# A change to a kernel

A Trainium2 kernel in raw Bass. Each change is traced through the code before it is run; then its result is given, and at the end why.

## The inputs

From the reference program:

~~~python
D_MODEL = 1024
BATCH = 1
SEQ = 256
DEPTH = 2
CHUNK = 64
RMS_EPS = 1e-6
CONV_WIDTH = D_MODEL // 2
SHORT_CONV_K = 3
SB_HEADS = 8
SB_HEAD_DIM = 64
SB_WIDTH = SB_HEADS * SB_HEAD_DIM
Q_BLOCK = 128
EVEN_PROJ = 3 * CONV_WIDTH + 3 * SB_WIDTH
EVEN_MIX = CONV_WIDTH + SB_WIDTH
D_INNER = 2 * D_MODEL
SSM_HEAD_DIM = 64
SSM_HEADS = D_INNER // SSM_HEAD_DIM
SSM_GROUPS = 8
SSM_HPG = SSM_HEADS // SSM_GROUPS
SSM_STATE = 128
SSM_CONV_K = 4
SSM_CONV_DIM = D_INNER + 2 * SSM_GROUPS * SSM_STATE
ODD_PROJ = D_INNER + SSM_CONV_DIM + SSM_HEADS
N_EXPERT_GROUPS = 4
EXPERTS_PER_GROUP = 8
N_EXPERTS = N_EXPERT_GROUPS * EXPERTS_PER_GROUP
TOP_K_EXPERT = 2
EXPERT_FF = 512
MOE_BLOCK = 256
kernel_name = 'hybrid_conv_stickbreak_ssd_hmoe'
~~~

The reference program's inputs, by name, type and shape:

~~~text
x: float32 [1, 256, 1024]
even_w_in: float32 [1, 1024, 3072]
even_conv_w: float32 [1, 3, 512]
even_w_out: float32 [1, 1024, 1024]
odd_in_proj: float32 [1, 1024, 6176]
odd_conv_w: float32 [1, 4, 4096]
odd_conv_b: float32 [1, 4096]
odd_dt_bias: float32 [1, 32]
odd_a_log: float32 [1, 32]
odd_d_skip: float32 [1, 32]
odd_norm_w: float32 [1, 2048]
odd_out_proj: float32 [1, 2048, 1024]
norm_mix: float32 [2, 1024]
norm_ffn: float32 [2, 1024]
router_g_w: float32 [2, 1024, 4]
router_g_b: float32 [2, 4]
router_e_w: float32 [2, 4, 1024, 8]
router_e_b: float32 [2, 4, 8]
expert_w_gate: float32 [2, 32, 1024, 512]
expert_w_up: float32 [2, 32, 1024, 512]
expert_w_down: float32 [2, 32, 512, 1024]
final_norm: float32 [1024]
~~~

## The kernel

This version passes the check below. Parts that the changes do not touch are left out, as marked.

~~~python
from contextlib import ExitStack
import concourse.bass as bass
from concourse import mybir
F32 = mybir.dt.float32
BF16 = mybir.dt.bfloat16
I32 = mybir.dt.int32
ALU = mybir.AluOpType
ACT = mybir.ActivationFunctionType
AX = mybir.AxisListType.X
P = 128
D = 1024
KC = D // P
TT = 2
SEQ = TT * P
# ... lines 15 to 18 left out
HEADS = 32
XB0, BB0, CB0 = 2048, 4096, 5120
DT0 = 6144
NE = 32
NG = 4
EPG = 8
FF = 512
QUAD = 4
CAP = 32
LOOP = range(2, 7)
SLOT = [0, 1, 2, 0, 1, 2, 0, 1] + [2, 0, 1, 0] * len(LOOP) + [1, 2, 0, 1]
DSLOT = [0, 1, 2, 3, 4, 0, 1, 2] + [4, 0, 1, 2] * len(LOOP) + [4, 0, 1, 3]
# ... lines 31 to 35 left out
LISTED = 8
FAR = 1000
OV_AT = 27
# ... lines 39 to 44 stand in the diff
EPS = 1e-6
BIG = 1.0e30
STEEP = 2.0 ** 80
APART = 2.0 ** 120
ds = bass.ds
PARAMS = (("conv", P), ("vec", 60), ("dskip", HEADS // 2), ("nffn", 2 * KC), ("rbias", 2 * (NG + NE)),
          ("wr", 2 * KC * (NG + NE + 1)), ("dtb", HEADS), ("alog", HEADS), ("wdt", KC * HEADS))
def uses(slots, s, n):
    return slots[:n].count(s)
def gu_loads(l, e):
    s = SLOT[e]
    n = uses(SLOT, s, e + 1)
    pieces = ((5, 3) if n == 1 else (6, 5))[s] if s < 2 else (3, 1)[l]
    earlier = uses(SLOT, s, NE) + (6, 5, 3)[s] if l else 0
# ... lines 59 to 69 left out
x_in0 x_in1 x_in2 x_in3 x_tok0 x_tok1 par_in fnorm_in out_stored
consts_pool
c0_in c1_in c2_in wo_in
gu_in0 gu_in1 gu_in2 dn_in0 dn_in1 dn_in2 dn_in3 dn_in3b dn_in4
dve_chain act_chain pool_chain ovf_chain
z_abs x_sq x_row x_hnt wr_done
sq_part ssq  tok_t hs_done res_in gu_res cnt_done ss_done ss_copied ss_t row_done row_copied hn_in raw_in bc0_norm
wv_in0 wv_in0b wv_in0c wv_in0d wv_in1 wqk_in0 wqk_in0b wqk_in1 wcg_in wout_in
v_done v_copied qk_done qk_copied gch_done hid_copied ch_done conv_done gb_done gb_used eo
sum_sq mean_sq rstd h_part y_ready
z_done z_copied z_log att_in att_exp att_t att_copied av_done av_copied oproj
dt_pre dt_ln dt_a cum_done cum_used alog_exp
z1_done z1_exp z1_silu x1_done x1_tap x1_conv x1_exp x1_silu bc_done bc_tap bc_conv bc_exp bc_silu
# ... lines 83 to 88 stand in the diff
def trunk_program(nc, x, x_cols, e_v, e_qk, e_ch, e_gb, e_out, o_z, o_x, o_bc, o_out, params_in,
                  expert_w_in, expert_w_down, final_norm, out):
    with ExitStack() as ctx:
# ... lines 92 to 95 left out
        S = {n: ctx.enter_context(nc.semaphore(n)) for n in SEMS}
# ... lines 97 to 100 left out
        def chunks(first, n):
            return front[:, NORM + CHUNK * first:NORM + CHUNK * (first + n)]
# ... lines 103 to 106 left out
        hsq = hs[:, :, :, :].rearrange("p t k m -> p (t k m)").rearrange("p (k s) -> p k s", k=KC)
        hnT = sb("hnT", [P, KC, SEQ])
        w_gu = [chunks(1, 4), chunks(5, 4)]
        w_dn = [sb(f"w_dn{s}", [P, FF // P, D]) for s in range(2)]
        w_dn4 = sb("w_dn4", [P, FF // P, D])
        w_x = sb("w_x", [P, 4, 2 * D])
# ... lines 113 to 130 left out
        esum = sb("esum", [P, NG + NE + 1])
# ... lines 132 to 141 left out
        def param(name):
            first = sum(n for _, n in PARAMS[:[a for a, _ in PARAMS].index(name)])
# ... lines 144 to 148 left out
        wdt = param("wdt").rearrange("p (k n) -> p k n", k=KC)
# ... lines 150 to 156 left out
        XDN = ARENA - FF // P * D
# ... lines 158 to 160 left out
        dn_rows = [[w_dn[i][:, j, :] for j in range(FF // P)] for i in range(3)]
        dn_rows.append([hn_flat[:, 0:D], hn_flat[:, D:], arena[:, DN3:DN3 + D], arena[:, DN3 + D:XDN]])
        dn_rows.append([w_dn4[:, j, :] for j in range(FF // P)])
        dn3_parts = [a.rearrange("p (j n) -> p j n", n=D) for a in (hn_flat, arena[:, DN3:XDN])]
# ... lines 165 to 200 left out
        raw = arena[:, 0:KC * SEQ].rearrange("p (k s) -> p k s", k=KC)
        dsR = sq[0:HEADS + 1, 0, :]
        ms, rg, rt = take(SEQ), take(SEQ), take(SEQ)
        csT = rt[0:HEADS, :]
        dtv, dta, csn = (take(TT, HEADS) for _ in range(3))
        w0 = take(HEADS)
# ... lines 207 to 210 left out
        PG = take(2 * SEQ, rows=NE)
        quad_slots = take(TT, QUAD * CAP)
        xs = take(KC, QUAD * CAP)
        o_iota = take(NE)
        yq = take(QUAD, 256)
# ... lines 216 to 221 stand in the diff
        o_slot = take(1)
        ov_first = take(OV_LIST)
        ov_cum, ov_ids, ov_base = take(NE), take(OV_LIST), take(OV_LIST)
        o_eg, o_hT = o_prod[:, 0, :], o_prod[:, 1, :]
# ... lines 226 to 231 left out
        def take_route(*shape, rows=P):
# ... lines 233 to 235 left out
            v = arena[0:rows, first_used[0]:first_used[0] + n]
# ... lines 237 to 240 left out
        lg = lower[:, 0:TT * (NG + NE)].rearrange("p (t e) -> p t e", t=TT)
# ... lines 242 to 249 left out
        def norm_parts():
            return [(t, i) for t in range(TT) for i in range(2)]
        sums = st[:, 0:4, :].rearrange("p a t -> p (a t)").rearrange("p (t a) -> p t a", t=TT)
        fnorm = w_x[:, 1, 0:D]
        y_out = w_c[0][:, :, :, :].rearrange("p k a b -> p (k a b)").rearrange("p (t d) -> p t d", t=TT)
        acc = ps("acc", [P, 4, 512])
        pa, pb, wa, wb = (ps(n, [P, 512]) for n in ("pa", "pb", "wa", "wb"))
        BANKS = [pa, pb, wa, wb]
        TOK = [pa, pb, wa, pa]
        pa2, pb2 = (b[:, :].rearrange("p (a b) -> p a b", a=2) for b in (pa, pb))
        def sums_of(t, i):
            return acc[:, 2 * i:2 * i + 2, SEQ * t:SEQ * t + SEQ]
        xz = [(pb, pa)[g % 2] for g in range(ODD_UNITS)]
        bcs = [pb if g and g % 2 == 0 else pa for g in range(ODD_UNITS)]
        xz2, bcs2 = ([b[:, :].rearrange("p (a b) -> p a b", a=2) for b in banks] for banks in (xz, bcs))
        B_ps = pb
        o_B = pa
        XG = pb[:, :].rearrange("p (k s) -> p k s", k=KC // 2)
        XG2 = wa[:, :].rearrange("p (k s) -> p k s", k=KC // 2)
# ... lines 269 to 274 stand in the diff
        cs_d = nc.dram_tensor("cs_rows", (HEADS, SEQ), F32, kind="Internal").ap()
        block = ctx.enter_context(nc.Block())
        @block.sync
        def _(sp_):
# ... lines 279 to 294 left out
            def expert_part(l, e, part, after=None, which=None, half=None):
                if after is not None:
                    sp_.wait_ge(S["dn_done" if part == 2 else "gu_done"], after + 1)
# ... lines 298 to 301 left out
                w = (expert_w_in, None, expert_w_down)[part][l, ds(e if which is None else which, 1), :, :]
# ... lines 303 to 307 left out
                s, rows = DSLOT[e], w.rearrange("a (p j) n -> p (a j) n", p=P)
                if s == 4:
                    sp_.dma_start(w_dn4[:, :, :], rows).then_inc(S["dn_in4"], 16)
# ... lines 311 to 319 stand in the diff
                                      ).then_inc((S["dn_in3"], S["dn_in3b"])[i], 16)
            def rows_in(l, e, dst, k0, k1, sem):
                sp_.dma_start(dst, expert_w_in[l, e][:, 2 * FF * k0:2 * FF * k1]).then_inc(S[sem], 16)
            def late_rows(l, e, k0, k1, sem):
                rows_in(l, e, (late3, late4)[e - 3][:, 2 * FF * k0:2 * FF * k1], k0, k1, sem)
            def half_page(l, e, half):
                k0, k1 = KC // 2 * half, KC // 2 * half + KC // 2
                s = SLOT[e]
                rows_in(l, e, w_gu[s][:, 2 * FF * k0:2 * FF * k1], k0, k1, ("gu_in0", "gu_in1", "gu_in2")[s])
            def overflow_weights(l):
# ... lines 330 to 332 left out
                with sp_.If(k0 < k1):
                    sp_.wait_ge(S["dn_done"], NE * l + OV_AT + 1)
# ... lines 335 to 347 left out
            def expert_stream(l):
# ... lines 349 to 352 left out
                for n, (e, k0, k1) in enumerate(((3, 4, 5), (3, 5, 6), (3, 6, 8), (4, 0, 1), (4, 2, 4), (4, 4, 6), (4, 6, 8))):
# ... lines 354 to 356 left out
                for e in range(PRE, NE - 2):
                    which = expert_at(l, e)
                    for part in (2, 0):
                        expert_part(l, e, part, NE * l + previous(DSLOT if part == 2 else SLOT, e), which)
# ... lines 361 to 368 left out
            def late_params():
                sp_.dma_start(params[:, :], params_in).then_inc(S["par_in"], 16)
            for n in range(KC // 2):
                c = slice(NORM + 2 * SEQ * n if n else 0, NORM + 2 * SEQ * (n + 1))
                sp_.dma_start(front[:, c], x_cols[:, c]).then_inc(S[("x_in0", "x_in1", "x_in2", "x_in3")[n]], 16)
                half, k = divmod(2 * n, KC // 2)
                sp_.dma_start(we_v[:, 0, 2 * n:2 * n + 2, :], e_v[0, half][:, k:k + 2, :]
                              ).then_inc(S[("wv_in0", "wv_in0b", "wv_in0c", "wv_in0d")[n]], 16)
# ... lines 377 to 380 left out
            for half in range(2):
                k = slice(KC // 2 * half, KC // 2 * half + KC // 2)
                sp_.dma_start(we_v[:, 1, k, :], e_v[1, half]).then_inc(S["wv_in1"], 16)
# ... lines 384 to 460 left out
            sp_.wait_ge(S["dn_in3b"], 2 * uses(DSLOT, 3, NE) * 16)
            sp_.dma_start(fnorm, final_norm.partition_broadcast(P)).then_inc(S["fnorm_in"], 16)
            for t, i, sem, n in ((0, 0, "sum_sq", 5), (0, 1, "y_ready", 3), (1, 0, "sum_sq", 6), (1, 1, "y_ready", 4)):
# ... lines 464 to 501 left out
        def _(act):
            chain = Chain(act, S["act_chain"])
            def af(*a, **k):
                return nc.scalar.activation(*a, **k)
# ... lines 506 to 511 left out
            def route_squares(l):
                for n, (k0, k1) in enumerate(PIECES):
                    act.wait_ge(S["h_part"], 9 * l + n + 1)
                    af(hsq[:, k0:k1, :], resT[:, k0:k1, :], ACT.Square).then_inc(S["sq_part"], 1)
# ... lines 516 to 519 left out
            def tokens(l):
# ... lines 521 to 523 left out
                if l:
                    for half in range(2):
                        act.wait_ge(S["tok_t"], 4 + 2 * half + 2)
# ... lines 527 to 548 left out
            def even_v(i, bank):
# ... lines 550 to 556 left out
                af(vA[:, :, 256 * i:256 * i + 256], bank, ACT.Copy).then_inc(S["v_copied"], 1)
            def even_qk(u, bank):
                act.wait_ge(S["qk_done"], u + 1)
                af(qS[u % 2], bank[:, 0, :], ACT.Copy, scale=HD ** -0.5)
                af(kS[u % 2], bank[:, 1, :], ACT.Copy).then_inc(S["qk_copied"], 1)
            def even_hid(u, bank):
# ... lines 563 to 565 left out
                af(hidS, bank[:, 1, :], ACT.Copy).then_inc(S["hid_copied"], 1)
# ... lines 567 to 582 left out
            def even_attention_out(u):
                act.wait_ge(S["av_done"], u + 1)
                af(mixA[:, EVEN_UNITS + u, :], acc[:, 2 + u % 2, 0:SEQ], ACT.Copy).then_inc(S["av_copied"], 1)
# ... lines 586 to 610 left out
            def outputs_of(l, e):
                q, j = divmod(e, QUAD)
                act.wait_ge(S["dn_done"], NE * l + e + 1)
                if j == 0:
                    act.wait_ge(S["comb_part"], q * 4 + (NE * l + 4))
                for c in range(4):
                    r = slice(32 * c, 32 * c + 32)
                    ins = af(yq[r, (c + j) % 4, :], Y_ps[r, :], ACT.Copy)
                ins.then_inc(S["y_copied"], 1)
            def overflow(k):
                act.wait_ge(S["ov_gu"], k + 1)
                af(o_eg, GU[0][:, 0, :], ACT.Exp, scale=-1.0).then_inc(S["ov_act"], 1)
                act.wait_ge(S["ov_dn"], k + 1)
                af(o_y, Y_ps, ACT.Copy).then_inc(S["ov_act"], 1)
            def output_alone(l, e):
# ... lines 626 to 632 stand in the diff
                act.wait_ge(S["route_d"], l + 1)
                af(ee[:, :, 0:5], dd[:, :, 0:5], ACT.Exp, scale=1.0 / STEEP).then_inc(S["route_e"], 1)
                for e in range(NE):
                    E = NE * l + e
                    if e == 1:
                        act.wait_ge(S["pos_t"], l + 1)
                        af(PG, pb[0:NE, :], ACT.Copy).then_inc(S["pg_done"], 1)
# ... lines 640 to 643 left out
                    if 0 < e <= ALONE:
                        outputs_of(l, e - 1)
                    if e == NE - 3:
                        output_alone(l, e - 1)
                        output_alone(l, e)
                    if e == NE - 1:
                        output_alone(l, e - 1)
# ... lines 651 to 653 left out
                    if e == WIDE + 1:
                        act.wait_ge(S["w_dn"], l + 1)
                        af(o_y, Y_ps, ACT.Copy).then_inc(S["w_act"], 1)
                    if e == OV_AT + 1:
                        act.wait_ge(S["table_done"], l + 1)
                        k0 = act.value_load(table[0:1, l:l + 1], min_val=0, max_val=OV_LIST)
                        k1 = act.value_load(table[0:1, l + 1:l + 2], min_val=0, max_val=OV_LIST)
# ... lines 661 to 667 stand in the diff
                return af(e, e, ACT.Exp, scale=-1.0)
            def odd_z(g):
                act.wait_ge(S["z1_done"], g + 1)
                chain.link(af(ez, xz2[g], ACT.Exp, scale=-1.0))
                sigmoid(ez).then_inc(S["z1_exp"], 1)
            def first_tap(src, tiles):
                for j, tile in enumerate(tiles):
# ... lines 675 to 697 left out
                act.wait_ge(S["seg_done"], g + 1)
                af(decay, decay, ACT.Exp).then_inc(S["decay_done"], 1)
            def odd_rstd(g):
# ... lines 701 to 709 stand in the diff
            act.wait_ge(S["ss_done"], 1)
            af(dsR, wb[0:HEADS + 1, 0:SEQ], ACT.Copy).then_inc(S["ss_copied"], 1)
            act.wait_ge(S["ss_t"], 1)
            row_rstd(token_rows(wa)[:, :, HEADS])
            act.wait_ge(S["par_in"], 16)
# ... lines 715 to 720 left out
            af(rg, wb[:, SEQ:], ACT.Copy).then_inc(S["row_copied"], 1)
            odd_bc_tap(0)
            act.wait_ge(S["cum_done"], 1)
            af(csT[:, :], wa[0:HEADS, 0:SEQ], ACT.Copy).then_inc(S["cs_copied"], 1)
# ... lines 725 to 730 left out
            for g in range(ODD_UNITS):
# ... lines 732 to 739 left out
                if more:
                    odd_bc(g + 1)
# ... lines 742 to 751 stand in the diff
                act.wait_ge(S["y_ready"], t + 1)
                act.wait_ge(S["rstd"], TT + NORMS - 1 + t)
                af(y_out[:, t, 0:512], y_out[:, t, 0:512], ACT.Copy, scale=st[:, 4, t:t + 1]).then_inc(S["sum_sq"], 1)
        @block.vector
        def _(dve):
# ... lines 757 to 765 left out
            def residual_mixer(l):
                def residual(n):
                    k0, k1 = PIECES[n]
                    dve.wait_ge(S["eo"], 5 * l + n + 1)
                    v.tensor_tensor(resT[:, k0:k1, :], resT[:, k0:k1, :],
                                    acc[:, :, :].rearrange("p b (k s) -> p (b k) s", k=2)[:, k0:k1, :], ALU.add
                                    ).then_inc(S["h_part"], 1)
                def add_squares(n, a, m):
                    dve.wait_ge(S["sq_part"], 9 * l + n + 1)
                    if n > 1:
                        dve.wait_ge(S["ssq"], 5 * l + (n - 1 if n < 4 else n))
                    v.tensor_tensor(hsq[:, a, :], hsq[:, a, :], hsq[:, m, :], ALU.add).then_inc(S["ssq"], 1)
                def fold():
                    dve.wait_ge(S["ssq"], 5 * l + 3)
                    v.tensor_tensor(hsq[:, 0, :], hsq[:, 0, :], hsq[:, 1, :], ALU.add).then_inc(S["ssq"], 1)
                residual(0)
                residual(1)
                add_squares(1, slice(0, 2), slice(2, 4))
# ... lines 784 to 786 left out
                if l:
                    residual(4)
                    add_squares(3, slice(0, 2), slice(6, 8))
                    fold()
                else:
                    add_squares(3, slice(0, 2), slice(6, 8))
# ... lines 793 to 810 left out
            v.tensor_scalar(slot_id2[:, :], slot_id[:, :], float(CAP), None, ALU.add).then_inc(S["comb_part"], 4)
# ... lines 812 to 864 left out
            dve.wait_ge(S["par_in"], 16)
# ... lines 866 to 1008 left out
            def gathered(q, l, half):
                dve.wait_ge(S["gath_done"], PARTS * l + FIRST + 2 * (q - 1) + half + 1)
# ... lines 1011 to 1019 left out
            def slot_gates(q, e, l, b):
                dve.wait_ge(S["b_done"], e + (NE * l + 1))
                if b == 0:
                    dve.wait_ge(S["comb_part"], q * 4 + (NE * l + 4))
                link(v.tensor_scalar(G4[b], B_ps[:, 0:SEQ], slot_id[:, :], None, ALU.is_equal))
                v.tensor_tensor(G4[b], G4[b], B_ps[:, SEQ:], ALU.mult).then_inc(S["g4_done"], 1)
# ... lines 1026 to 1041 left out
            def second_product(l):
# ... lines 1043 to 1047 left out
                v.transpose(out=o_hT, in_=every_fourth(o_eg)).then_inc(S["w_vec"], 1)
            def overflow(k, l):
# ... lines 1050 to 1067 left out
                v.transpose(out=o_hT, in_=every_fourth(o_eg)).then_inc(S["ov_vec"], 1)
                assert oc.n == 9
            def moe(l):
                route(l)
                swap_columns(l)
                for e in range(NE):
# ... lines 1074 to 1087 left out
                    if E:
                        dve.wait_ge(S["ht_done"], E)
                    v.tensor_tensor(hb, eg, GU[e % 2][:, 1, :], ALU.mult).then_inc(S["h_done"], 1)
                    dve.wait_ge(S["h_done"], E + 1)
                    if E:
                        dve.wait_ge(S["dn_done"], E - (e == NE - 1))
                    v.transpose(out=o_hT if e == NE - 1 else hT, in_=every_fourth(hb)).then_inc(S["ht_done"], 1)
# ... lines 1095 to 1120 left out
                    if e in (LISTED + 1, LISTED + 2):
                        overflow_pairs(l, e - LISTED - 1)
                    if e == LISTED + 3:
# ... lines 1124 to 1139 stand in the diff
            moe(0)
            dve.wait_ge(S["ss_t"], 1)
            ds2 = wa[:, 0:64 * TT].rearrange("p (t b) -> p t b", t=TT)
            dve.wait_ge(S["rstd"], TT + 2)
            for t in range(TT):
                ins = v.scalar_tensor_tensor(dtv[:, t, :], ds2[:, t, 0:HEADS], st[:, 4, t:t + 1], dtb[:, :],
                                             ALU.mult, ALU.add)
# ... lines 1147 to 1153 stand in the diff
                dve.wait_ge(S["z1_exp"], g + 1)
                v.tensor_tensor(sz, ez, xz2[g], ALU.mult).then_inc(S["z1_silu"], 1)
            def taps(src, tiles):
                for m in (1, 2, 3):
                    for j, tile in enumerate(tiles):
# ... lines 1159 to 1180 left out
            link(v.tensor_tensor(dta, dtv, w0.unsqueeze(1).to_broadcast([P, TT, HEADS]), ALU.mult))
# ... lines 1182 to 1188 left out
            cum = wb[:, 0:TT * HEADS].rearrange("p (t n) -> p t n", t=TT)
# ... lines 1190 to 1192 left out
            def odd_segments(g):
                dve.wait_ge(S["csr_in"], 16 * (g + 1))
                for b, (d, first) in enumerate(((decay0, 0), (decay1, P))):
# ... lines 1196 to 1229 left out
            def odd_mean(g):
                dve.wait_ge(S["yss_done"], g + 1)
                v.tensor_scalar(ms, wb[:, 0:SEQ], 1.0 / 256, EPS, ALU.mult, ALU.add).then_inc(S["yms_done"], 1)
# ... lines 1233 to 1265 left out
            odd_mix(ODD_UNITS - 1)
            raise_diagonal(FAR)
# ... lines 1268 to 1276 stand in the diff
                v.tensor_tensor(y_out[:, t, 0:512].rearrange("p (b n) -> p b n", b=2), sums_of(t, 0),
                                fnorm[:, 0:512].rearrange("p (b n) -> p b n", b=2), ALU.mult
                                ).then_inc(S["y_ready"], 1)
            def normed(t):
                dve.wait_ge(S["rstd"], TT + NORMS - 1 + t)
                v.scalar_tensor_tensor(y_out[:, t, 512:].rearrange("p (b n) -> p b n", b=2), sums_of(t, 1),
# ... lines 1283 to 1292 stand in the diff
            normed(1)
        @block.tensor
        def _(pe):
            mm = nc.tensor.matmul
            def warm(n):
                for i in range(n):
                    mm(pa[:, :], zero_bf[:, :], zero_row, start=True, stop=True, skip_group_check=True)
            def project(dst, w, j, src=hnT):
                for k in range(KC):
                    ins = mm(dst, w[:, k, j, :], src[:, k, :], start=(k == 0), stop=(k == KC - 1))
                return ins
            def logits_of(l, n):
                pe.wait_ge(S["h_part"], 9 * l + n + 1)
                for k in range(*PIECES[n]):
                    for t in range(TT):
                        mm(wb[:, 64 * t:64 * t + NG + NE + 1], resT[:, k, P * t:P * t + P], wr[:, l, k, :],
                           start=(k == 0 and t == 0), stop=False, skip_group_check=True)
            def square_sum(a, last=False):
                for t in range(TT):
                    ins = mm(wb[:, 64 * t:64 * t + NG + NE + 1], a[:, P * t:P * t + P], esum[:, :],
                             start=False, stop=last, skip_group_check=True)
                return ins
            def out_project(m, u):
# ... lines 1316 to 1322 left out
                for n, (k0, k1) in enumerate(PIECES if last else ((0, KC),)):
                    if n == len(PIECES) - 1:
                        pe.wait_ge(S["h_part"], 9 + 3)
                    for k in range(k0, k1):
                        b, i = divmod(k, 2)
                        for j in range(2):
                            ins = mm(acc[:, b, 256 * i:256 * i + 256], w[:, j, 256 * b + P * i:256 * b + P * i + P],
                                     m[:, j, :], start=(u == 0 and i == 0 and j == 0), stop=False, skip_group_check=True)
# ... lines 1331 to 1342 left out
            def even_v(i, bank, between=None):
                if i == 0:
                    for k in range(KC):
                        if k % 2 == 0:
                            pe.wait_ge(S[("wv_in0", "wv_in0b", "wv_in0c", "wv_in0d")[k // 2]], 16)
# ... lines 1348 to 1405 left out
            def even_values(u):
# ... lines 1407 to 1410 left out
                for hh in range(2):
# ... lines 1412 to 1414 left out
                    ins = mm(o[:, P:SEQ], vA[:, 1, c], attT[:, hh, SEQ:], start=False, stop=True,
                             skip_group_check=True)
                ins.then_inc(S["av_done"], 1)
            def even_out():
# ... lines 1419 to 1421 left out
                for n, (k0, k1) in enumerate(PIECES):
                    if n == len(PIECES) - 1:
                        pe.wait_ge(S["h_part"], 3)
# ... lines 1425 to 1469 left out
            def route(l):
                logits_of(l, 4)
                pe.wait_ge(S["sq_part"], 9 * l + 5)
# ... lines 1473 to 1475 left out
                square_sum(hsq[:, 0, :], last=True).then_inc(S["logits"], 1)
                if l:
                    for half in range(2):
                        for t in range(TT):
                            for j in range(4):
                                first = SEQ * t + P * (j % 2)
# ... lines 1482 to 1485 left out
                    for i in range(3):
                        ins = mm(wa[:, :], zero_bf[:, :], zero_row, start=True, stop=True,
                                 skip_group_check=True)
# ... lines 1489 to 1504 left out
                mm(wa[:, 0:2 * NE], upper[:, :], mask.rearrange("p t e -> p (t e)"), start=True, stop=False,
                   skip_group_check=True)
# ... lines 1507 to 1509 left out
                mm(wb[:, 0:NE], ones[:, :], mask[:, 1, :], start=False, stop=True).then_inc(S["cnt_done"], 1)
# ... lines 1511 to 1516 left out
            def rows_of(e, l):
                pe.wait_ge(S["prep_sel"], NE * l + e + 1)
                if l or not isinstance(e, int) or e:
                    pe.wait_ge(S["g4_done"], NE * l + e)
                mm(B_ps[:, :], sel, PG, start=True, stop=True).then_inc(S["b_done"], 1)
            def gather_quad(q, l):
                pe.wait_ge(S["quad_sel"], NE // QUAD * l + q + 1)
                pe.wait_ge(S["g4_done"], QUAD * q + (NE * l - 1))
# ... lines 1525 to 1553 left out
            def gate_up(xb, c0, w, gu, quad_in=None, ks=range(KC), half_sem=None):
                for k in ks:
                    if quad_in is not None and k == 0:
# ... lines 1557 to 1560 left out
                    if half_sem is not None and k in (1, 3, 5):
                        ins.then_inc(half_sem, 1)
                return ins
            def first_gate_up(l):
# ... lines 1565 to 1567 left out
                for part in range(FIRST):
# ... lines 1569 to 1573 left out
                        ins = gate_up(xs, 0, page_of(0), GU[0], ks=(1,))
                    else:
                        ins = gate_up(xs, 0, page_of(0), GU[0], ks=(2 * part, 2 * part + 1))
# ... lines 1577 to 1586 stand in the diff
                        b = (c + turn) % 4
# ... lines 1588 to 1593 stand in the diff
                        half = slice(P * i, P * i + P)
                        a, m = (G4[b][:, half], yq[:, b, :]) if l else (yq[:, b, half], G4[b])
                        ins = mm(acc[:, b, 256 * i:256 * i + 256], a, m, start=False, stop=False, skip_group_check=True)
                    ins.then_inc(S["comb_part"], 1)
            def combine(l, g4, y):
                for i in range(2):
                    for c in range(4):
                        r, half = slice(32 * c, 32 * c + 32), slice(P * i, P * i + P)
                        a, m = (g4[r, half], y[r, :]) if l else (y[r, half], g4[r, :])
                        ins = mm(acc[:, c, 256 * i:256 * i + 256], a, m,
                                 start=False, stop=False, skip_group_check=True, tile_position=(32 * c, 0))
                return ins
            def overflow(k, l):
# ... lines 1607 to 1616 left out
                down(o_hT, dn_rows[OV_DSLOT]).then_inc(S["ov_dn"], 1)
                pe.wait_ge(S["ov_act"], k * 2 + 2)
                combine(l, o_G4, o_y).then_inc(S["ov_done"], 1)
            def second_rows(l):
                pe.wait_ge(S["w_vec"], 3 * l + 1)
                pe.wait_ge(S["ht_done"], NE * l + WIDE - 1)
                mm(o_B[:, :], o_sel, PG, start=True, stop=True)
                pe.wait_ge(S["g4_done"], NE * l + WIDE)
# ... lines 1625 to 1630 left out
            def second_down(l):
                pe.wait_ge(S["y_copied"], NE * l + WIDE + 1)
                pe.wait_ge(S["w_vec"], 3 * l + 3)
                down(o_hT, dn_rows[DSLOT[WIDE]]).then_inc(S["w_dn"], 1)
# ... lines 1635 to 1637 left out
            def sum_alone(l, e):
                pe.wait_ge(S["y_copied"], NE * l + e + 1)
                pe.wait_ge(S["g4_done"], NE * l + e + 1)
                combine(l, G4[e - ALONE], yq[:, e - ALONE, :]).then_inc(S["comb_part"], 1)
            def down_of(l, e):
                s = DSLOT[e]
                loads = uses(DSLOT, s, NE) * l + uses(DSLOT, s, e + 1)
# ... lines 1645 to 1654 stand in the diff
            def middle_quad(l, q):
                for j in range(QUAD):
                    e, first, before = QUAD * q + j, QUAD * LOOP[0] + j, QUAD * LOOP[0] + j - 1
                    s, d = SLOT[first], DSLOT[before]
                    each = SLOT[QUAD * LOOP[0]:QUAD * LOOP[0] + QUAD].count(s)
                    pe.wait_ge((S["gu_in0"], S["gu_in1"], S["gu_in2"])[s],
                               16 * each * q + 16 * (gu_loads(l, first) - each * LOOP[0]))
                    gate_up(xs, CAP * j, gu_cols(s), GU[j % 2],
                            2 * q + (PARTS * l + FIRST) if j == 0 else None).then_inc(S["gu_done"], 1)
                    loads = uses(DSLOT, d, NE) * l + uses(DSLOT, d, before + 1) - LOOP[0]
                    pe.wait_ge((S["dn_in0"], S["dn_in1"], S["dn_in2"], S["dn_in3"], S["dn_in4"])[d], 16 * q + 16 * loads)
                    pe.wait_ge(S["ht_done"], QUAD * q + (NE * l + j))
                    pe.wait_ge(S["y_copied"], QUAD * q + (NE * l + j - 1))
                    down(hT, dn_rows[d], turn=(j - 1) % QUAD).then_inc(S["dn_done"], 1)
# ... lines 1669 to 1673 left out
            def combine_of(l, q):
                pe.wait_ge(S["y_copied"], NE * l + QUAD * q + QUAD)
                pe.wait_ge(S["g4_done"], NE * l + QUAD * q + QUAD)
                combine_quad(l)
            def moe(l):
                route(l)
                for e in range(NE):
                    q, j = divmod(e, QUAD)
                    if q in LOOP:
# ... lines 1683 to 1685 left out
                        continue
# ... lines 1687 to 1703 left out
                    if e and e != NE - 2:
                        down_of(l, e - 1)
# ... lines 1706 to 1717 left out
                    if e == NE - 3:
                        down_of(l, e)
                    if e in (NE - 3, NE - 2):
                        rows_of(e + 1, l)
                        sum_alone(l, e - 1)
                    if e == NE - 2:
                        warm(6)
# ... lines 1725 to 1730 left out
                    if e == OV_AT + 1:
                        pe.wait_ge(S["table_done"], l + 1)
                        k0 = pe.value_load(table[0:1, l:l + 1], min_val=0, max_val=OV_LIST)
                        k1 = pe.value_load(table[0:1, l + 1:l + 2], min_val=0, max_val=OV_LIST)
                        with pe.If(k0 < k1):
# ... lines 1736 to 1745 stand in the diff
                if g == 1:
                    pe.wait_ge(S["bc_conv"], 1)
# ... lines 1748 to 1761 left out
            def raw_bc(j, ks):
                for k in ks:
# ... lines 1764 to 1778 stand in the diff
            pe.wait_ge(S["ss_copied"], 1)
            for t in range(TT):
                ins = nc.tensor.transpose(wa[:, 64 * t:64 * t + HEADS + 1], dsR[:, P * t:P * t + P],
                                          ident[0:HEADS + 1, 0:HEADS + 1])
# ... lines 1783 to 1785 left out
            for t in range(TT):
                ins = mm(wb[:, SEQ + P * t:SEQ + P * t + P], st[:, 4, t:t + 1].to_broadcast([P, P]), ident[:, :],
# ... lines 1788 to 1792 left out
            for k in range(KC):
                pe.wait_ge(S["hn_in"], k + 1)
                mm(pb[:, 0:SEQ], w_c[1][:, k, 0, :], hnT[:, k, :], start=(k == 0), stop=(k == KC - 1))
            pe.wait_ge(S["dt_a"], 1)
            pe.wait_ge(S["row_copied"], 1)
            mm(wb[:, 0:2 * HEADS], upper[:, :], dta.rearrange("p t n -> p (t n)"), start=True, stop=False,
               skip_group_check=True)
            mm(wb[:, HEADS:2 * HEADS], ones[:, :], dta[:, 0, :], start=False, stop=True, skip_group_check=True)
            mm(wa[0:HEADS, P:SEQ], dta[:, 1, :], upper[:, :], start=True, stop=False, skip_group_check=True)
            mm(wa[0:HEADS, P:SEQ], dta[:, 0, :], ones[:, :], start=False, stop=True, skip_group_check=True)
            mm(wa[0:HEADS, 0:P], dta[:, 0, :], upper[:, :], start=True, stop=True, skip_group_check=True
               ).then_inc(S["cum_done"], 1)
            project(pb[:, SEQ:], w_c[1], 1).then_inc(S["x1_done"], 1)
            odd_bc(1)
            def odd_scores(g):
# ... lines 1808 to 1817 left out
                for t in range(TT):
                    for j in range(2):
                        ins = nc.tensor.transpose(wb[:, 256 * t + P * j:256 * t + P * j + P],
# ... lines 1821 to 1830 left out
            def odd_ss(g):
                pe.wait_ge(S["yz_done"], g + 1)
                mm(wb[:, 0:SEQ], ones[:, :], sq[:, 0, :], start=True, stop=True).then_inc(S["yss_done"], 1)
# ... lines 1834 to 1875 left out
def small_pages(a):
    import numpy as _np
    def rows(*parts):
# ... lines 1879 to 1920 left out
~~~

## The check

Each version is built for the chip and then run in the instruction-level simulator with its race detector on. The run must end, and the outputs must be finite and agree with the reference within bounds. A version can fail by a data race, a semaphore race, a deadlock, NaN or inf, wrong values, a read of memory that it has not written, or a refusal by the build. The simulator fills memory that was never written with NaN and refuses most reads of bytes that still belong to an earlier tile. The race detector takes semaphore waits and drains, with what follows from them, as order. Queue order serves between TensorE's matmuls and transposes, except in the row-tile case below; on another engine it does not order a compute instruction's write after an earlier compute instruction's read, whatever the distance. It also counts as data races, when nothing orders them, two engines on one PSUM bank and 32-partition quadrant, reads included; two matmuls from different row tiles of one tiling mode into one bank and quadrant; and two Pool instructions in which different Q7 cores both read or both write the same 16 partitions, the cores being counted from each operand's start partition. A wait on an engine's compute instruction covers its earlier compute instructions. Most reads of SBUF or PSUM bytes last written under another tensor's name are refused, padding included.

## Change 1, to the kernel above

~~~diff
--- before.py
+++ after.py
@@ -39,6 +39,7 @@
 OV_SLOT, OV_DSLOT = SLOT[OV_AT], DSLOT[OV_AT]
 OV_LIST = 32
 ALONE = NE - QUAD
+SQUARED = (1, 0, 3, 2)
 NORMS = 5
 PIECES = ((0, 2), (2, 4), (4, 5), (6, 8), (5, 6))
 MAXB = SEQ // CAP
@@ -83,6 +84,7 @@
 cs_copied cs_out csr_in seg_done decay_done cb_done xst_done xdt_done y_done yz_done yss_done yms_done yguess mix1_done
 logits route_d route_e mask_done ranks table_done pos_t pg_done
 gu_half prep_sel quad_sel b_done g4_done gath_done xs_done gu_done gexp h_done ht_done dn_done y_copied comb_part
+dn_half y_half comb_half
 order_done w_vec w_act w_b w_gu w_dn w_done
 ov_in ov_vec ov_act ov_b ov_gu ov_dn ov_done
 """.split()
@@ -216,6 +218,7 @@
         G4 = [take(SEQ) for _ in range(QUAD)]
         sixth0 = arena[:, 2 * CHUNK:2 * CHUNK + 2 * FF]
         last0 = arena[:, CHUNK:2 * CHUNK]
+        y_halves = [yq[0:64, QUAD - 1, :], yq[64:P, QUAD - 1, :]]
         sel = take(P, rows=NE)
         o_S, o_G4, o_xs = take(TT, CAP), take(SEQ), take(KC, CAP)
         o_prod = take(2, P)
@@ -269,6 +272,7 @@
         XG1 = pa[:, :].rearrange("p (k s) -> p k s", k=KC // 2)
         o_XG = pb[:, 0:256].rearrange("p (k s) -> p k s", k=KC)
         Y_ps, Y_last = wb[:, 256:512], pb[:, 256:512]
+        Y_halves = [wb[0:64, 256:512], pb[64:P, 256:512]]
         GU = [b[:, 0:256].rearrange("p (g n) -> p g n", g=2) for b in (wa, pa)]
         h_d = x[0].rearrange("(t p) d -> p t d", p=P)
         out_d = out[0].rearrange("(t p) d -> p t d", p=P)
@@ -311,9 +315,14 @@
                 elif s < 3:
                     sp_.dma_start(w_dn[s][:, :, :], rows).then_inc((S["dn_in0"], S["dn_in1"], S["dn_in2"])[s], 16)
                 elif e == NE - 1:
-                    sp_.dma_start(dn3_parts[0], rows[:, 0:2, :]).then_inc(S["dn_in3"], 16)
-                    sp_.dma_start(dn3_parts[1][:, 0:1, :], rows[:, 2:3, :]).then_inc(S["dn_in3b"], 16)
-                    sp_.dma_start(dn3_parts[1][:, 1:2, :], rows[:, 3:4, :]).then_inc(S["wv_in0b"], 16)
+                    for n in range(2):
+                        c = slice(D // 2 * n, D // 2 * n + D // 2)
+                        sp_.dma_start(dn3_parts[0][:, :, c], rows[:, 0:2, c]).then_inc(S[("dn_in3", "wv_in0b")[n]], 16)
+                        if n == 0:
+                            sp_.dma_start(dn3_parts[1][:, :, c], rows[:, 2:4, c]).then_inc(S["dn_in3b"], 16)
+                            continue
+                        sp_.dma_start(dn3_parts[1][:, 0:1, c], rows[:, 2:3, c]).then_inc(S["wv_in0c"], 16)
+                        sp_.dma_start(dn3_parts[1][:, 1:2, c], rows[:, 3:4, c]).then_inc(S["wv_in0d"], 16)
                 else:
                     for i in range(2) if half is None else (half,):
                         sp_.dma_start(dn3_parts[i], rows[:, 2 * i:2 * i + 2, :]
@@ -626,7 +635,13 @@
                 act.wait_ge(S["dn_done"], NE * l + e + 1)
                 if e == ALONE:
                     act.wait_ge(S["comb_part"], ALONE + (NE * l + 4))
-                af(yq[:, e - ALONE, :], Y_last if e == NE - 1 else Y_ps, ACT.Copy).then_inc(S["y_copied"], 1)
+                af(yq[:, e - ALONE, :], Y_ps, ACT.Copy).then_inc(S["y_copied"], 1)
+            def last_first_half(l):
+                act.wait_ge(S["dn_half"], l + 1)
+                af(y_halves[0], Y_halves[0], ACT.Copy).then_inc(S["y_half"], 1)
+            def last_second_half(l):
+                act.wait_ge(S["dn_done"], NE * l + NE)
+                af(y_halves[1], Y_halves[1], ACT.Copy).then_inc(S["y_copied"], 1)
             def moe(l):
                 route_squares(l)
                 tokens(l)
@@ -661,7 +676,7 @@
                         with act.If(k0 < k1):
                             with act.Fori(k0, k1) as k:
                                 overflow(k)
-                output_alone(l, NE - 1)
+                last_first_half(l)
             moe(0)
             def sigmoid(e):
                 chain.link(af(e, e, ACT.Ln, bias=one_c[:, :]))
@@ -701,9 +716,12 @@
                 act.wait_ge(S["yms_done"], g + 1)
                 chain.link(af(rg, ms, ACT.Ln))
                 af(rg, rg, ACT.Exp, scale=-0.5).then_inc(S["yguess"], 1)
-            act.wait_ge(S["comb_part"], NE + 4)
-            for b in (2, 3, 0, 1):
-                if b < 2:
+            act.wait_ge(S["comb_half"], 1)
+            for b in SQUARED:
+                if b == 3:
+                    last_second_half(0)
+                    act.wait_ge(S["comb_part"], NE + 4)
+                if b % 2 == 0:
                     act.wait_ge(S["raw_in"], b + 1)
                 af(hsq[:, 2 * b:2 * b + 2, :], acc[:, b, :].rearrange("p (k s) -> p k s", k=2), ACT.Square
                    ).then_inc(S["sq_part"], 1)
@@ -742,10 +760,12 @@
                     odd_decay(g + 1)
             odd_rstd(ODD_UNITS - 1)
             moe(1)
-            act.wait_ge(S["comb_part"], 2 * NE + 4)
-            for t, i in norm_parts():
-                if t and i == 0:
-                    act.wait_ge(S["y_ready"], 1)
+            act.wait_ge(S["comb_half"], 2)
+            for t, i in ((0, 0), (1, 0), (0, 1), (1, 1)):
+                if (t, i) == (1, 0):
+                    last_second_half(1)
+                if (t, i) == (0, 1):
+                    act.wait_ge(S["comb_part"], 2 * NE + 4)
                 af(squares[:, t, 512 * i:512 * i + 512].rearrange("p (b n) -> p b n", b=2), sums_of(t, i),
                    ACT.Square, accum_out=sums[:, t, i:i + 1]).then_inc(S["sum_sq"], 1)
             for t in range(TT):
@@ -1124,16 +1144,18 @@
                         overflow_list(l)
                     if e == WIDE - 2:
                         second_select(l)
-                dve.wait_ge(S["comb_part"], NE * (l + 1) + 4)
                 if l == 0:
+                    dve.wait_ge(S["comb_half"], 1)
                     for c in range(4):
-                        if c > 1:
-                            dve.wait_ge(S["sq_part"], 5 + c - 1)
+                        if c == 2:
+                            dve.wait_ge(S["comb_part"], NE + 4)
+                        if c % 2:
+                            dve.wait_ge(S["sq_part"], 5 + c)
                         for k in (2 * c, 2 * c + 1):
                             ins = v.tensor_scalar(raw[:, k, :], acc[:, c, SEQ * (k % 2):SEQ * (k % 2) + SEQ],
                                                   norm_w[:, 1, k:k + 1], None, ALU.mult)
                         ins.then_inc(S["raw_in"], 1)
-                    for n, c in enumerate((2, 3, 0, 1)):
+                    for n, c in enumerate(SQUARED):
                         dve.wait_ge(S["sq_part"], 5 + n + 1)
                         v.tensor_copy(resT[:, 2 * c:2 * c + 2, :], acc[:, c, :].rearrange("p (t n) -> p t n", t=2)
                                       ).then_inc(S["h_part"], 1)
@@ -1147,7 +1169,7 @@
             ins.then_inc(S["dt_pre"], 1)
             dve.wait_ge(S["row_done"], 1)
             for k in range(KC):
-                dve.wait_ge(S["h_part"], 5 + (k // 2 + 2) % 4 + 1)
+                dve.wait_ge(S["h_part"], 5 + SQUARED.index(k // 2) + 1)
                 v.scalar_tensor_tensor(hnT[:, k, :], resT[:, k, :], norm_w[:, 1, k:k + 1], wb[:, SEQ:],
                                        ALU.mult, ALU.mult).then_inc(S["hn_in"], 1)
             def odd_z(g):
@@ -1268,9 +1290,9 @@
             residual_mixer(1)
             moe(1)
             def mean_square(t):
-                dve.wait_ge(S["sum_sq"], 2 * t + 1)
+                dve.wait_ge(S["sum_sq"], t + 1)
                 link(v.tensor_scalar(sums[:, t, 2:3], sums[:, t, 0:1], 1.0 / D, EPS, ALU.mult, ALU.add))
-                dve.wait_ge(S["sum_sq"], 2 * t + 2)
+                dve.wait_ge(S["sum_sq"], t + 3)
                 v.scalar_tensor_tensor(st[:, 5, t:t + 1], sums[:, t, 1:2], 1.0 / D, sums[:, t, 2:3], ALU.mult, ALU.add
                                        ).then_inc(S["mean_sq"], 1)
             def weighted(t):
@@ -1283,10 +1305,9 @@
                                        st[:, 4, t:t + 1], fnorm[:, 512:].rearrange("p (b n) -> p b n", b=2),
                                        ALU.mult, ALU.mult).then_inc(S["y_ready"], 1)
             dve.wait_ge(S["fnorm_in"], 16)
-            dve.wait_ge(S["sum_sq"], 1)
+            dve.wait_ge(S["sum_sq"], 2)
             weighted(0)
             mean_square(0)
-            dve.wait_ge(S["sum_sq"], 3)
             weighted(1)
             mean_square(1)
             normed(0)
@@ -1577,10 +1598,8 @@
                     if part < FIRST - 1:
                         ins.then_inc(S["gu_half"], 1)
                 ins.then_inc(S["gu_done"], 1)
-            def down(ht, rows, turn=0, y=Y_ps, half_in=None, last_in=None):
+            def down(ht, rows, turn=0, y=Y_ps, half_in=None):
                 for j in range(4):
-                    if last_in is not None and j == 3:
-                        pe.wait_ge(S["wv_in0b"], last_in)
                     if half_in is not None and j == 2:
                         pe.wait_ge(S["dn_in3b"], half_in)
                     for c in range(4):
@@ -1588,6 +1607,53 @@
                         ins = mm(y[32 * c:32 * c + 32, :], ht[:, 32 * j:32 * j + 32],
                                  rows[j][:, 256 * b:256 * b + 256], start=(j == 0), stop=(j == 3))
                 return ins
+            def last_down(l, n):
+                for j in range(4):
+                    if j == 0 and n:
+                        pe.wait_ge(S["wv_in0b"], 16 * l + 32)
+                    if j == 2:
+                        if n:
+                            pe.wait_ge(S["wv_in0c"], 16 * l + 32)
+                        else:
+                            pe.wait_ge(S["dn_in3b"], 16 * uses(DSLOT, 3, NE) * (l + 1))
+                    if j == 3 and n:
+                        pe.wait_ge(S["wv_in0d"], 16 * l + 32)
+                    for c in (2 * n, 2 * n + 1):
+                        ins = mm((Y_ps, Y_last)[n][32 * c:32 * c + 32, :], o_hT[:, 32 * j:32 * j + 32],
+                                 dn_rows[3][j][:, 256 * c:256 * c + 256], start=(j == 0), stop=(j == 3))
+                return ins
+            def last_combine(l, n):
+                g4, y = G4[QUAD - 1], yq[:, QUAD - 1, :]
+                for i in range(2):
+                    for c in (2 * n, 2 * n + 1):
+                        r, half = slice(32 * c, 32 * c + 32), slice(P * i, P * i + P)
+                        a, m = (g4[r, half], y[r, :]) if l else (y[r, half], g4[r, :])
+                        ins = mm(acc[:, c, 256 * i:256 * i + 256], a, m,
+                                 start=False, stop=False, skip_group_check=True, tile_position=(32 * c, 0))
+                return ins
+            def dt_and_squares(n):
+                b = SQUARED[n]
+                pe.wait_ge(S["raw_in"], n + 1)
+                for k in (2 * n, 2 * n + 1):
+                    mm(wb[0:HEADS, 0:SEQ], wdt[:, k, :], raw[:, k, :], start=(k == 0), stop=(k == KC - 1))
+                pe.wait_ge(S["sq_part"], 5 + n + 1)
+                for k in (2 * b, 2 * b + 1):
+                    ins = mm(wb[HEADS:HEADS + 1, 0:SEQ], esum[:, NG + NE:], hsq[:, k, :],
+                             start=(k == 2 * SQUARED[0]), stop=(k == 2 * SQUARED[3] + 1))
+                return ins
+            def last_expert(l):
+                pe.wait_ge(S["dn_in3"], 16 * uses(DSLOT, 3, NE) * (l + 1))
+                pe.wait_ge(S["ht_done"], NE * l + NE)
+                pe.wait_ge(S["g4_done"], NE * l + NE)
+                last_down(l, 0).then_inc(S["dn_half"], 1)
+                pe.wait_ge(S["y_half"], l + 1)
+                last_combine(l, 0).then_inc(S["comb_half"], 1)
+                last_down(l, 1).then_inc(S["dn_done"], 1)
+                if l == 0:
+                    pe.wait_ge(S["par_in"], 16)
+                    dt_and_squares(0)
+                pe.wait_ge(S["y_copied"], NE * l + NE)
+                last_combine(l, 1).then_inc(S["comb_part"], 1)
             def combine_quad(l):
                 for b in range(4):
                     for i in range(2):
@@ -1645,10 +1711,6 @@
                 pe.wait_ge((S["dn_in0"], S["dn_in1"], S["dn_in2"], S["dn_in3"], S["dn_in4"])[s], loads * 16)
                 half_in = loads * 16 if s == 3 else None
                 pe.wait_ge(S["ht_done"], NE * l + e + 1)
-                if e == NE - 1:
-                    pe.wait_ge(S["g4_done"], NE * (l + 1))
-                    down(o_hT, dn_rows[s], y=Y_last, half_in=half_in, last_in=16 * l + 32).then_inc(S["dn_done"], 1)
-                    return
                 if NE * l + e:
                     pe.wait_ge(S["y_copied"], NE * l + e)
                 down(hT, dn_rows[s], turn=e % QUAD if e < ALONE else 0, half_in=half_in).then_inc(S["dn_done"], 1)
@@ -1736,10 +1798,7 @@
                             with pe.Fori(k0, k1) as k:
                                 overflow(k, l)
                 sum_alone(l, NE - 2)
-                down_of(l, NE - 1)
-                sum_alone(l, NE - 1)
-                if l == 0:
-                    warm(4)
+                last_expert(l)
             moe(0)
             def odd_bc(g):
                 pe.wait_ge(S["c2_in"], g * 16 + 16)
@@ -1764,15 +1823,8 @@
                     ins = mm(pa[:, SEQ * j:SEQ * j + SEQ], w_c[2][:, k, j, :], raw[:, k, :],
                              start=(k == 0), stop=(k == KC - 1))
                 return ins
-            pe.wait_ge(S["par_in"], 16)
-            for n, b in enumerate((2, 3, 0, 1)):
-                pe.wait_ge(S["raw_in"], n + 1)
-                for k in (2 * n, 2 * n + 1):
-                    mm(wb[0:HEADS, 0:SEQ], wdt[:, k, :], raw[:, k, :], start=(k == 0), stop=(k == KC - 1))
-                pe.wait_ge(S["sq_part"], 5 + n + 1)
-                for k in (2 * b, 2 * b + 1):
-                    ins = mm(wb[HEADS:HEADS + 1, 0:SEQ], esum[:, NG + NE:], hsq[:, k, :],
-                             start=(k == 4), stop=(k == 3))
+            for n in (1, 2, 3):
+                ins = dt_and_squares(n)
             ins.then_inc(S["ss_done"], 1)
             pe.wait_ge(S["c2_in"], 16)
             raw_bc(0, (0, 1))
~~~

### Trace

1. Hunks in order.
- `SQUARED = (1, 0, 3, 2)`; new semaphores `dn_half y_half comb_half`.
- `y_halves`: yq[0:64,3], yq[64:128,3]. `Y_halves`: wb[0:64,256:512], pb[64:128,256:512].
- SP, expert 31: five column-half DMAs on dn_in3, dn_in3b, wv_in0b, wv_in0c, wv_in0d.
- ACT: `output_alone` reads only Y_ps; two half copies; moe ends with `last_first_half`.
- ACT layer 0: squares of acc banks 1,0,3,2. Final squares in order (0,0),(1,0),(0,1),(1,1).
- DVE: raw loop waits, copies in SQUARED order, hnT waits, sum_sq counts.
- PE: `last_in` removed; `last_down`, `last_combine`, `dt_and_squares`, `last_expert` added; expert-31 branch and `warm(4)` removed; dt loop n = 1..3.

2. DMA counts. DSLOT has slot 3 at e=3 and e=31, so uses = 2. dn_in3 and dn_in3b get one increment each per expert: 32*(l+1), matching the waits. wv_in0b/c/d stand at 16 from the opening loads, then 32 and 48, matching `16 * l + 32`. Half 0 reads columns 0:512 (c=0,1): rows 0,1 under dn_in3, rows 2,3 under dn_in3b at j=2. Half 1 reads 512:1024: wv_in0b at j=0, wv_in0c at j=2, wv_in0d at j=3. All covered. SP's own wait on dn_in3b >= 64 is still reached. The call site for e=31 is left out.

3. `last_down(l,0)` now writes wb[0:64,256:512], where before expert 31 wrote pb. Has ACT finished reading Y_ps for expert 30? `sum_alone(l, NE - 2)` directly before waits y_copied >= 32l+31, which is that copy. Half 1 writes pb[64:128] after g4_done >= 32l+32, the last `slot_gates` read of B_ps. Closed by those two waits. The c-groups have `start=(j == 0)` in separate quadrants, so no group clears another's bits.

4. Half copies. ACT reads wb quadrants 0,1 after dn_half; PE waits y_half before `last_combine(l,0)` reads yq[0:64,3]. The later `dt_and_squares(0)` writes wb partitions 0..32, quadrants 0,1, after that same y_half wait, so it is ordered after ACT's read. yq[:,3] was last read by `combine_of` of quad 6, earlier on PE than dn_half. ACT reading pb quadrants 2,3 waits dn_done = 32l+32; PE next writes pb after y_copied = 32l+32.

5. Row tiles in `last_combine`: tile (32c,0) writes bank acc[:,c], the same mapping as `combine`, so each bank sees one row tile. Half 0 touches banks 0,1, half 1 banks 2,3. Engines released by comb_half read only banks 0,1 until comb_part.

6. Layer 0 tail, ACT against DVE on acc. The Trainium skill, PSUM — Partial Sum Buffer, states that two engines on one bank and quadrant collide, reads included. sq_part is 5 after `route_squares(0)` (DVE's original `5 + n + 1` confirms it). ACT: bank 1 → 6; raw_in>=1, bank 0 → 7; second half, comb_part 36, bank 3 → 8; raw_in>=3, bank 2 → 9. DVE: c=0 bank 0 → raw_in 1; c=1 waits sq_part 6 (bank 1 done); c=2 waits comb_part 36, bank 2 → raw_in 3; c=3 waits sq_part 8 (bank 3 done). Every pair is on different banks or ordered. Copies of banks 1,0,3,2 wait 6,7,8,9, the matching squares. hnT waits h_part 5+index+1, the copy of bank k//2: k=0 → 7, k=2 → 6, k=7 → 8.

7. Deadlock, layer 0? PE after dn_done waits raw_in 1 (DVE needs only comb_half), sq_part 6 (ACT needs comb_half), y_copied 32. ACT reaches `last_second_half(0)` after raw_in 1 and needs dn_done 32, already issued. PE then raises comb_part 36. No cycle. Accumulation flags: wdt group start k=0, stop k=7, quadrant 0; esum group k order 2,3,0,1,6,7,4,5, start k=2, stop k=5, quadrant 1. Correct.

8. New early writes under comb_half instead of comb_part. DVE writes raw = arena[:,0:2048], chunks k=0..3 (columns 0:1024), while PE still has `last_down(0,1)` (reads o_hT, hn_flat, arena[DN3:XDN]) and `last_combine(0,1)` (G4[3], yq) to run. Do these overlap raw? The start of `take`, DN3 and ARENA are left out. `sixth0` and `last0` at CHUNK offsets in arena suggest that arena holds gate-up weights, read before dn_half. ACT writes hsq k=0..3 (hs); hn_flat by name belongs to hnT, but its definition is left out. No overlap is shown.

9. Final squares. ACT: (0,0) reads banks 0,1 after comb_half 2 → sum_sq 1; second half; (1,0) banks 0,1 → 2; comb_part 68; (0,1) banks 2,3 → 3; (1,1) banks 2,3 → 4. DVE waits sum_sq 2, then `weighted` reads banks 0,1 only, after both ACT reads; the dropped y_ready wait guarded exactly this pair. `mean_square(0)` waits 1 and 3, `mean_square(1)` 2 and 4, matching the new order. `normed(0)` reads banks 2,3 after `mean_square(1)`'s wait on 4. ACT's later y_out scaling waits y_ready t+1 and gives sum_sq 5,6 as SP expects.

10. `weighted(1)` lost its own wait on sum_sq 3, which `mean_square(0)` before it now makes, and `weighted(0)` no longer follows comb_part 68. They write y_out[:,t,0:512] in w_c[0] and read fnorm in w_x. Could PE still read w_c[0] in half 1? Its operands are dn_rows[3], o_hT, G4[3], yq, none printed as w_c[0]. Do ACT's `squares` alias y_out? If so, (0,0) and (1,0) precede sum_sq 2, and later squares write columns 512:, which `normed` writes after sum_sq 4. If `squares` aliases other memory, its first write now comes before half 1 of the down product; that definition is left out.

11. Semaphore races. comb_half, dn_half and y_half each have one incrementing engine, once per layer. y_copied and comb_part totals per layer stay 32: `output_alone` at 28, 29, 30 plus `last_second_half`; `sum_alone` 28..30 plus `last_combine(l,1)`. sq_part in layer 1 starts at 9, as `9 * l` expects. Operands: 64-partition PSUM reads starting at 0 and 64 into matching SBUF partitions are legal fp32 copies; matmul outputs start at 32c.

12. Weighing. No printed line yields a fault: counts agree, banks are split or ordered, and flags match the new order. The riskiest printed access is PE's write into wb quadrants 0,1 in `dt_and_squares(0)` against ACT's read of `Y_halves[0]`, closed by `pe.wait_ge(S["y_half"], l + 1)`. Residual risk lies in unseen aliasing of raw, hsq or squares with half-1 operands, which would appear as a data race. The forecast is a pass.

Verdict before the run: it passes the check (chance of passing: 69 in 100).

### Result

The version passed the check. It also gave the right result on a Trainium2 chip.

## Why change 1 passed

A near version failed with a data race:

~~~text
PsumBankConflict: PSUM bank conflict (core 0): PE WRITE(acc) and the earlier PE WRITE(acc) both use PSUM bank 0, partitions 0-31, and nothing orders them: the earlier instruction is PE instruction #2226 and engine PE is only synchronized with PE instructions through #2225. PSUM collision: two Tensor Engine matmuls from different row tiles (stationary operands at SBUF partitions 0 and 32, tiling mode 32x128) write the same PSUM bank quadrant (partitions 0-127 and 0-127) without ordering. The PE array runs different row tiles of one tiling mode concurrently; on trn2 this is NRT error 1004 (PSUM_COLLISION) at 4 or more fp32 columns per matmul and silently wrong sums at 1-2 columns.
[cut]
~~~

From that version to this one (the hunks that bear on the fault; one other is left out):

~~~diff
--- before.py
+++ after.py
@@ -219,5 +219,5 @@
         sixth0 = arena[:, 2 * CHUNK:2 * CHUNK + 2 * FF]
         last0 = arena[:, CHUNK:2 * CHUNK]
-        y_halves = [yq[:, QUAD - 1, 0:P], yq[:, QUAD - 1, P:]]
+        y_halves = [yq[0:64, QUAD - 1, :], yq[64:P, QUAD - 1, :]]
         sel = take(P, rows=NE)
         o_S, o_G4, o_xs = take(TT, CAP), take(SEQ), take(KC, CAP)
@@ -272,6 +272,6 @@
         XG1 = pa[:, :].rearrange("p (k s) -> p k s", k=KC // 2)
         o_XG = pb[:, 0:256].rearrange("p (k s) -> p k s", k=KC)
-        Y_ps = wb[:, 256:512]
-        Y_halves = [wb[:, 256:384], pb[:, 256:384]]
+        Y_ps, Y_last = wb[:, 256:512], pb[:, 256:512]
+        Y_halves = [wb[0:64, 256:512], pb[64:P, 256:512]]
         GU = [b[:, 0:256].rearrange("p (g n) -> p g n", g=2) for b in (wa, pa)]
         h_d = x[0].rearrange("(t p) d -> p t d", p=P)
@@ -1614,21 +1617,18 @@
                         else:
                             pe.wait_ge(S["dn_in3b"], 16 * uses(DSLOT, 3, NE) * (l + 1))
-                    for c in range(4):
-                        first = D // 2 * n + P * c
-                        ins = mm(Y_halves[n][32 * c:32 * c + 32, :], o_hT[:, 32 * j:32 * j + 32],
-                                 dn_rows[3][j][:, first:first + P], start=(j == 0), stop=(j == 3))
+                    if j == 3 and n:
+                        pe.wait_ge(S["wv_in0d"], 16 * l + 32)
+                    for c in (2 * n, 2 * n + 1):
+                        ins = mm((Y_ps, Y_last)[n][32 * c:32 * c + 32, :], o_hT[:, 32 * j:32 * j + 32],
+                                 dn_rows[3][j][:, 256 * c:256 * c + 256], start=(j == 0), stop=(j == 3))
                 return ins
             def last_combine(l, n):
-                g4, y = G4[QUAD - 1], y_halves[n]
+                g4, y = G4[QUAD - 1], yq[:, QUAD - 1, :]
                 for i in range(2):
-                    for c in range(4):
-                        r, b, half = slice(32 * c, 32 * c + 32), 2 * n + c // 2, slice(P * i, P * i + P)
-                        if l:
-                            dst, a, m = acc[:, b, 256 * i + P * (c % 2):256 * i + P * (c % 2) + P], g4[r, half], y[r, :]
-                        elif i:
-                            continue
-                        else:
-                            dst, a, m = acc[:, b, 256 * (c % 2):256 * (c % 2) + 256], y[r, :], g4[r, :]
-                        ins = mm(dst, a, m, start=False, stop=False, skip_group_check=True, tile_position=(32 * c, 0))
+                    for c in (2 * n, 2 * n + 1):
+                        r, half = slice(32 * c, 32 * c + 32), slice(P * i, P * i + P)
+                        a, m = (g4[r, half], y[r, :]) if l else (y[r, half], g4[r, :])
+                        ins = mm(acc[:, c, 256 * i:256 * i + 256], a, m,
+                                 start=False, stop=False, skip_group_check=True, tile_position=(32 * c, 0))
                 return ins
             def dt_and_squares(n):
~~~

The tightest place is `last_combine`, where matmuls from different row tiles are issued back to back with no wait between them. It holds because the bank follows the row tile: `acc[:, c, 256 * i:256 * i + 256]` with `tile_position=(32 * c, 0)` and `c in (2 * n, 2 * n + 1)`. Half 0 puts tiles 0 and 32 into banks 0 and 1. Half 1 puts tiles 64 and 96 into banks 2 and 3. The unchanged `combine` is protected by the same mapping. The mapping is possible because `Y_halves` and `y_halves` split by partition (`0:64`, `64:P`).

The near version split by column and chose `b = 2 * n + c // 2`. With n = 0, both c = 0 and c = 1 wrote bank 0, from stationary operands at partitions 0 and 32, which is what the message reports. #2226 is likely the c = 0 matmul.

The rule comes from the message and from the Trainium skill, PSUM — Partial Sum Buffer. Different row tiles of one tiling mode run concurrently and must not write one bank and quadrant unsynchronised. Disjoint columns do not help. The near version on a chip: not run.

The trace in hindsight. Step 5 decided it: "each bank sees one row tile" is the property the near version lost. It named no rule, though, and step 12 ranked the `wb` write behind `y_half` as riskier than this place. Steps 6, 7 and 9 recount correctly: sq_part 6 to 9, k order 2,3,0,1,6,7,4,5, sum_sq 1 to 4. Steps 2, 4, 8 and 10 rested on left-out lines: the call site for expert 31, the last reader of `yq[:, 3]`, and where `squares` and the half-1 operands compared with `raw` and `hsq` lie. Step 8's remark on what `arena` holds was a guess. The race detector found no unordered overlap there, which settles those doubts for the check.

To carry over. When a sum of matmuls with `tile_position` rows is split or remapped, list bank against row tile for each matmul. Two row tiles of one tiling mode writing one PSUM bank and quadrant need a wait or an explicit drain between them, even on disjoint columns.
